# A change to a kernel

A Trainium2 kernel in raw Bass. Each change is traced through the code before it is run; then its result is given, and at the end why.

## The inputs

From the reference program:

~~~python
D_MODEL = 1024
BATCH = 1
SEQ = 1024
DEPTH = 1
DEC_BATCH = 8
DEC_SEQ = 4
PAST_LEN = 1024
PAGE_SIZE = 128
POOL_WIDTH = D_MODEL // 2
POOL_WINDOWS = (2, 4, 8, 16)
POOL_GROUP = POOL_WIDTH // len(POOL_WINDOWS)
POOL_HIST = max(POOL_WINDOWS) - 1
ATTN_WIDTH = D_MODEL - POOL_WIDTH
HEAD_DIM = 64
N_HEADS = ATTN_WIDTH // HEAD_DIM
IDX_HEADS = 4
IDX_DIM = 64
TOPK_MAX = 256
Q_BLOCK = 128
D_FF = 4 * D_MODEL
NORM_EPS = 1e-6
NEG_INF = -1e30
IN_SPLITS = (POOL_WIDTH, ATTN_WIDTH, ATTN_WIDTH, ATTN_WIDTH,
             IDX_HEADS * IDX_DIM, IDX_DIM, IDX_HEADS)
IN_WIDTH = sum(IN_SPLITS)
kernel_name = 'hymba_pool_dsa_hybrid_step'
_drawn_inputs = setup_inputs
def setup_inputs(seed: int = 0) -> dict:
    key = jax.random.key(seed)
    ks = jax.random.split(key, 20)
    n_pages = PAST_LEN // PAGE_SIZE
    n_used = DEC_BATCH * n_pages
    n_pool = (n_used * 5) // 4
    f32 = jnp.float32
    nrm = lambda k, s, sc=1.0: jax.random.normal(k, s, f32) * sc
    page_table = jax.random.permutation(ks[7], n_pool)[:n_used].reshape(DEC_BATCH, n_pages).astype(jnp.int32)
    return {
        'x_prompt': nrm(ks[0], (BATCH, SEQ, D_MODEL)),
        'x_sample': nrm(ks[1], (DEC_BATCH, DEC_SEQ, D_MODEL)),
        'cache_k': nrm(ks[2], (DEPTH, n_pool, PAGE_SIZE, N_HEADS, HEAD_DIM)),
        'cache_v': nrm(ks[3], (DEPTH, n_pool, PAGE_SIZE, N_HEADS, HEAD_DIM)),
        'cache_kidx': nrm(ks[4], (DEPTH, n_pool, PAGE_SIZE, IDX_DIM)),
        'state_pool': nrm(ks[5], (DEPTH, DEC_BATCH, POOL_HIST, POOL_WIDTH)),
        'page_table': page_table,
        'ln1': 1.0 + nrm(ks[8], (DEPTH, D_MODEL), 0.1),
        'w_in': nrm(ks[9], (DEPTH, D_MODEL, IN_WIDTH), D_MODEL ** -0.5),
        'w_pool': nrm(ks[10], (DEPTH, len(POOL_WINDOWS), POOL_GROUP, POOL_GROUP), POOL_GROUP ** -0.5),
        'pool_scale': 1.0 + nrm(ks[11], (DEPTH, POOL_WIDTH), 0.1),
        'w_out': nrm(ks[12], (DEPTH, D_MODEL, D_MODEL), D_MODEL ** -0.5),
        'ln2': 1.0 + nrm(ks[13], (DEPTH, D_MODEL), 0.1),
        'w_ff1': nrm(ks[14], (DEPTH, D_MODEL, D_FF), D_MODEL ** -0.5),
        'w_ff2': nrm(ks[15], (DEPTH, D_FF, D_MODEL), D_FF ** -0.5),
        'ln_f': 1.0 + nrm(ks[16], (D_MODEL,), 0.1),
    }
def setup_inputs(seed=0):
    import zlib
    import numpy as np
    out = dict(_drawn_inputs(seed))
    spreads = {}
    factors = {}
    for name, (base, spread) in spreads.items():
        noise = np.random.default_rng([zlib.crc32(name.encode()), seed]).standard_normal(out[name].shape)
        drawn = base * np.exp(spread * noise) if base else spread * noise
        out[name] = __import__('jax').numpy.asarray(drawn.astype(out[name].dtype))
    for name, factor in factors.items():
        out[name] = (out[name] * factor).astype(out[name].dtype)
    return out
~~~

## The kernel

This version passes the check below. Parts that the changes do not touch are left out, as marked.

~~~python
import concourse.bass as bass
from concourse import mybir
from contextlib import ExitStack
def hymba_pool_dsa_step(nc, x_prompt, x_sample, cache_k, cache_v, cache_kidx, state_pool, page_table,
                        ln1, w_in, w_pool, pool_scale, w_out, ln2, w_ff1, w_ff2, ln_f,
                        y_prompt, y_sample, k_prompt, v_prompt, kidx_prompt, pool_prompt,
                        k_sample, v_sample, kidx_sample, pool_sample):
    F = mybir.dt.float32
    R = mybir.dt.float32r
    I = mybir.dt.int32
    BF = mybir.dt.bfloat16
    U8 = mybir.dt.uint8
    ALU = mybir.AluOpType
    ACT = mybir.ActivationFunctionType
    P = 128
    NP, D = x_prompt.shape[1], x_prompt.shape[2]
    NB, TS = x_sample.shape[0], x_sample.shape[1]
    NS = NB * TS
    T = NP + NS
    KC = D // P
# ... lines 21 to 32 left out
    TOPK = min(256, NP // 4)
    NT = NP // P + 1
    QB = NP // P
# ... lines 36 to 42 left out
    PS = 4
# ... lines 44 to 54 left out
    C4 = AW // P
# ... lines 56 to 85 left out
    with ctx:
        base = (nc.sbuf_base + 31) // 32 * 32
        def at(name, off, shape, dt):
            return nc.alloc_sbuf_tensor_at(name, shape, dt, offset=base + off, align_bytes=16)
# ... lines 90 to 93 left out
        A_M = A_V + NT * AW * 4
        A_T = A_M + (moff[QB] + T) * 4
        A_W = A_T + KC * T * 4
# ... lines 97 to 106 left out
        sqjunk = [at(f"sqjunk{i}", A_T + D * (8 + 4 * i), [P, D], F) for i in range(2)]
# ... lines 108 to 110 left out
        kidx_rows = at("kidx_rows", A_K, [P, NB, NPG, DI], F)
        vchunk = at("vchunk", A_K + 2 * T * 4, [P, 2, T], F)
        xrow = at("xrow", A_V, [P, NT, D], F)
        vrow = at("vrow", A_V, [P, NT, AW], F)
        srel = at("srel", A_V, [P, SK], F)
        zqi = at("zqi", A_V + SK * 4, [P, 2, IH, NB * (NS + TS)], F)
        A_KT = A_V + (SK + 2 * IH * NB * (NS + TS)) * 4
        kidxT = at("kidxT", A_KT, [P, 2, NPG // 2 * PAGE], F)
        qswap = at("qswap", A_KT + NPG * PAGE * 4, [P, IH // 2, NS], F)
        XB = QB * P * 4
        xblk = [at(f"xblk{i}", A_K + i * T * 4 if i < C4 else A_V + (i - C4) * XB, [P, QB, P], F) for i in range(C4 + 1)]
        xslot = [m if m < C4 else m - C4 + 1 if m < KC - 1 else C4 for m in range(KC)]
        sqacc = at("sqacc", A_V + 2 * XB, [P, T], F)
        sqt = [at(f"sqt{i}", A_V + 2 * XB + T * 4 + i * TG[0][1] * 4, [P, TG[0][1]], F) for i in range(2)]
        assert 2 * XB + T * 4 + 2 * TG[0][1] * 4 <= (NT - 1) * AW * 4 and XB <= NP * 4
        xs_row = at("xs_row", A_M + AW * 4, [NS, D], F)
        score = at("score", A_M, [P, moff[QB] + T], F)
        SO = moff[QB]
        smask_r = at("smask_r", A_M + SO * 4, [P, T], R)
        chunk = [at(f"chunk{c}", A_Q + c * (16 + T) * 4 if c < 2 else A_K + 2 * T * 4 - (4 - c) * (16 + T) * 4,
                    [P, 16 + T], F) for c in range(C4)]
        pwork = [at("pwork0", A_Q + 2 * (16 + T) * 4, [P, 16 + T], F)]
        pooled = at("pooled", A_T, [P, C4, T], F)
        hist = at("hist", A_T, [NB * HIST, PW], F)
        RT = P * first_ranked
        qst = at("qst", A_T, [P, 2, IH, NP - RT], R)
        kst = at("kst", A_T + 2 * IH * (NP - RT) * 4, [P, NP], R)
        kirow = at("kirow", A_T + (2 * IH * (NP - RT) + NP) * 4, [P, NT, DI + IH], F)
        klow = at("klow", A_Q + 3 * T * 4, [P, NP], R)
        A_R = A_T + C4 * T * 4
        krow = at("krow", A_R, [P, 2, NT, P], F)
        pwork.append(at("pwork1", A_R + 2 * NT * P * 4, [P, 16 + T], F))
        A_U = A_R + 2 * NT * P * 4 + (16 + T) * 4
        UT = 16 + NS
        utail = at("utail", A_U, [UT, PW], F)
        ew = at("ew", A_U + PW * 4, [P, 2, NB, HIST + TS], F)
        assert A_T + (2 * IH * (NP - RT) + NP + NT * (DI + IH)) * 4 <= A_U + PW * 4
        assert A_U + PW * 4 + 2 * NB * (HIST + TS) * 4 <= A_T + KC * T * 4
        sjunk = [at("sjunk0", A_Q + 3 * (16 + T) * 4, [P, SK], BF),
                 at("sjunk1", A_Q + 3 * (16 + T) * 4 + SK * 2, [P, P * (QB - 1)], BF)]
# ... lines 151 to 161 stand in the diff
        assert (C4 + 1) * D * 4 <= (PS - 1) * PB
        pageT = at("pageT", A_V, [P, 2, BG, C4, PAGE], F)
        assert 2 * PB <= (NT - 1) * AW * 4
        zq = at("zq", A_M, [P, C4, NB, H, TS], F)
        sorow = at("sorow", A_M, [P, AW], F)
        sprob = at("sprob", A_M + C4 * NB * HQ * 4, [P, G, SK], F)
        sprobT = at("sprobT", A_M + (C4 * NB * HQ + G * SK) * 4, [P, G, NPG + 1, P], F)
        assert C4 * NB * HQ + G * SK <= moff[QB] and C4 * NB * HQ + G * (SK + (NPG + 1) * P) <= moff[QB] + T
        acc = at("acc", A_Q, [P, KC, T], F)
        HS = FG * T * 4
        hid_hi = [at(f"hid_hi{i}", A_V + 2 * i * HS, [P, FG, T], R) for i in range(2)]
        hid_lo = [at(f"hid_lo{i}", A_V + (2 * i + 1) * HS, [P, FG, T], R) for i in range(2)]
        stg = at("stg", A_V + 4 * HS, [P, 3, HT], F)
        TH = HK * HT * 4
        t_at = {"T2": 0, "T1": 1, "T3": 2, "T4": 3}
        t_hi = {n: at(f"hi_{n}", A_V + 2 * j * TH, [P, HK, HT], R) for n, j in t_at.items()}
        t_lo = {n: at(f"lo_{n}", A_V + (2 * j + 1) * TH, [P, HK, HT], R) for n, j in t_at.items()}
        t_f = {n: at(f"f_{n}", A_V + (2 * j + 1) * TH, [P, HK, HT], F) for n, j in t_at.items()}
        hid_d = nc.dram_tensor("hidden_dram", (DFF // P, P, T), F, kind="Internal").ap()
        hraw = [at("hraw0", A_V + 2 * HS, [P, FG, T], F), at("hraw1", A_X + XN, [P, FG, T], F),
                at("hraw2", A_X + XN + HS, [P, FG, T], F)]
        yrow = at("yrow", A_V, [P, NT - 1, D], F)
        ysrow = at("ysrow", A_V + 4 * HS, [NS, D], F)
        assert (NT - 1) * D * 4 <= 2 * HS and D * 4 <= 3 * HT * 4 and A_V + 4 * HS + 3 * HT * 4 <= A_W
        WB = KC * P * 4
        w_raw = [at(f"w_raw{s}", A_W + s * WB, [P, KC * P], F) for s in range(2)]
        w_hi = [at(f"w_hi{s}", A_W + (2 + s) * WB, [P, KC * P], R) for s in range(2)]
        w_lo = [at(f"w_lo{s}", A_W + (4 + s) * WB, [P, KC * P], R) for s in range(2)]
        u_sb = [at(f"u_sb{i}", A_W + 4 * WB + i * HT * 4, [P, HT], F) for i in (1, 0, 2)]
        wr = w_raw + [at(f"wr{2 + s}", A_W + (2 + s) * WB, [P, KC * P], F) for s in range(2)]
        wl_hi = [at(f"wl_hi{i}", A_X + 2 * i * WB, [P, KC * P], R) for i in range(FG)]
        wl_lo = [at(f"wl_lo{i}", A_X + (2 * i + 1) * WB, [P, KC * P], R) for i in range(FG)]
        ygT = at("ygT", A_X + XN, [P, KC, T], F)
        assert 2 * FG * WB <= XN
        ysqt = at("ysqt", A_W + 2 * WB, [P, 2, TG[0][1]], F)
        ysq = at("ysq", A_W + 4 * WB, [P, NT * P], F)
        small = [A_S]
        def sm(name, shape, dt=F):
            n = 4 if dt in (F, I) else 2
            size = n
# ... lines 202 to 225 left out
        assert C4 * NB * (HIST + TS) >= 2 * 4 * DH
# ... lines 227 to 244 left out
        nmx = sm("nmx", [P, 4])
        den = sm("den", [P, 2, H])
        rden = sm("rden", [P, 2, H])
        assert base + small[0] <= nc.sbuf_usable_end, (base + small[0], nc.sbuf_usable_end)
        bank = [ctx.enter_context(nc.psum_tensor(f"bank{b}", [P, 512], F)) for b in range(8)]
        plan, uses = {}, [0] * 8
        def take(name, b):
            plan[name] = (b, uses[b])
            uses[b] += 1
        for i in range(3):
            for k in range(KC):
                take(("xT", 1, i, k), 4 + k % 4)
        take("hist", 6)
        def plan_proj(n):
            for g in range(3):
                take(("proj", n, g), 3 * (n % 2) + g)
        def plan_rows(n):
            for i in range(3):
                take(("rows", n, i), 6 + i % 2)
        head_tiles = [(0, 0), (1, 0), (0, 1), (0, 2), (1, 1), (1, 2)]
        for q, (n, g) in enumerate(head_tiles):
            take(("proj", n, g), q % 4)
        plan_proj(2)
        plan_rows(N_KI)
        for b in range(NB):
            take(("kidxT", b), 3 + b % 2)
        for i in range(3):
            take(("ssc", i), i)
        scored = []
        for pair in range(0, len(ranked), 2):
            for h in range(IH):
                for j in ranked[pair:pair + 2]:
                    for hf, c in enumerate(range(0, P * (j + 1), 512)):
                        take(("score", j, h, hf), 5 + len(scored) % 3)
                        scored.append((j, h, hf, c, min(512, P * (j + 1) - c)))
        def mixed(b):
            return scored[6 * (b - 2):6 * (b - 1)] if 2 <= b < NB else scored[6 * (NB - 2):]
        for i in range(3):
            take(("ssum", i), 3 + i % 2)
        take("utail", 7)
        for n in range(3, N_OUT):
# ... lines 286 to 294 stand in the diff
        def n_half(j):
            return (P * (j + 1) + 511) // 512
        chunks = 0
        for u, (j, c) in enumerate(units):
            for hf in range(n_half(j)):
                for e in range(2):
                    take(("qk", 2 * u + e, hf), 2 * (chunks % 2) + e)
                chunks += 1
        turns = 0
        for i, (j, h) in enumerate(heads):
            for hf in range(n_half(j)):
                take(("pT", i, hf), 4 + turns % 2)
                turns += 1
        for q in range(NU // 2):
            take(("o", q), 6 + q % 2)
        def on_act(i, hf):
            return hf == 0 or i % 2 == 0
        KM = C4
        k_tiles = [(m, g) if g < 3 else None for m in range(KM) for g in range(4)]
        v_tiles = [(m, g) for m in range(KM, KC) for g in range(3)]
        v_upto = [min(G * NPG, (8 * t + 12) // 5) for t in range(len(v_tiles))]
        for g in range(G):
            for p in range(NPG):
                for j in range(BG):
                    take(("kT", g, p, j), 3 + (BG * p + j) % 3)
            for i in range(3):
                take(("sqk", g, i), i)
        for t in range(3 * KM):
            take(("proj", N_OUT + t // 3, t % 3), 6 + t % 2)
        for g in range(G):
            for i in range(3):
                take(("spT", g, i), 3 + i)
            take(("so", g), 7 - g)
            take(("soT", g), 7 - g)
        for m in range(KM, KC):
            for g in range(3):
                take(("proj", N_OUT + m, g), 3 * (m % 2) + g)
        take(("hs", 0), 7)
        take(("hs", 1), 6)
        take(("smp", 0), 6)
        take(("smp", 1), 7)
        take("smpT", 6)
        take(("R", 0), 7)
        take(("R", 1), 7)
        take(("hs", 2), 6)
        take(("R", 2), 7)
# ... lines 341 to 343 left out
        for i, g in first_tiles:
            take(("up", i, g), 3 * (i % 2) + g)
        bp, yp, xp_, dp = (6, 7), (1, 2), (4, 5), (0, 3)
        for pr in range(NPR):
            for name, pair in zip(PRODS, (bp, yp, xp_, dp, bp, dp, bp)):
                for s in range(2):
                    take((name, pr, s), pair[s])
            bp, yp, dp = yp, dp, bp
        for gi in range(NG - 1):
            for m in range(KC):
                for g in range(3):
                    take(("dn", gi, m, g), 3 * (m % 2) + g)
        LT = 4
        last_tiles = [(g, i, m) for g in range(3) for i in range(FG) for m in range(2)]
        for q in range(len(last_tiles)):
            take(("last", q), q % LT)
        for g in range(2):
            take(("ssqy", g), 7)
            for t in range(*TT[g]):
                for i in range(2):
                    take(("yT", t, i), 4 + (2 * t + i) % 3)
        for name, b in (((6, 0), 4), ((7, 0), 5), ((8, 0), 6), ((6, 1), 0), ((7, 1), 1), ((8, 1), 2)):
            take(("yT",) + name, b)
        take(("ssqy", 2), 7)
# ... lines 368 to 413 left out
        s_phi = sem("pool_high")
# ... lines 415 to 421 left out
        s_pg = [sem(f"page_loaded{s}") for s in range(PS)]
# ... lines 423 to 480 left out
        def _(sp):
# ... lines 482 to 514 left out
            def unit_load(i):
# ... lines 516 to 520 left out
                if PS <= i < PS + G * NPG:
                    wait_full(sp, ("kT", (i - PS) // NPG, (i - PS) % NPG, BG - 1))
                elif i >= PS:
                    sp.wait_ge(s_pv, i - PS + 1 - G * NPG)
                for j in range(BG):
                    pages_in(page[i % PS][:, j, :], src, g * BG + j, p, s_pg[i % PS])
# ... lines 527 to 610 left out
        def _(pool):
# ... lines 612 to 678 left out
            for u in range(2):
                for half, src in ((u, qiT[:, 0:2, NP:T]), (1 - u, qswap[:, :, :])):
# ... lines 681 to 717 left out
            def pool_part(c, i):
                src, es = chunk[c][:, :], ext[:, c]
                cur, ecur = (src, es) if i == 0 else (pwork[(i - 1) % 2][:, :], ew[:, (i - 1) % 2])
                if i == 0:
# ... lines 722 to 728 left out
                    did(nc.gpsimd.tensor_copy(ext[:, c, :, HIST:HIST + TS],
                                              src[:, 16 + NP:16 + T].rearrange("p (b t) -> p b t", b=NB)))
                    pool.wait_ge(s_pw, step[0])
                if i <= c:
                    lag = 1 << i
                    dst, edst = pwork[i % 2][:, :], ew[:, i % 2]
                    did(nc.gpsimd.tensor_tensor(dst[:, 16:16 + NP], cur[:, 16:16 + NP], cur[:, 16 - lag:16 - lag + NP], ALU.add))
# ... lines 736 to 738 left out
                else:
                    did(nc.gpsimd.tensor_tensor(cur[:, 16:32], cur[:, 16:32], rcnt[:, c, :], ALU.mult))
                    did(nc.gpsimd.tensor_copy(cur[:, 16 + NP:16 + T].rearrange("p (b t) -> p b t", b=NB),
# ... lines 742 to 783 left out
            for c in range(C4):
                for u in range(2):
                    nc.gpsimd.tensor_copy(zq[DH * u:DH * u + DH, c, :, 2 * c + u, :],
                                          qT[DH * u:DH * u + DH, c, NP:T].rearrange("p (b t) -> p b t", b=NB)).then_inc(s_zq, 1)
# ... lines 788 to 860 left out
        def _(act):
# ... lines 862 to 922 left out
            for u in range(2):
                r = slice(DI * u, DI * u + DI)
                nc.scalar.activation(qh[r, :, u, :], qiT[r, 0:2, RT:NP], ACT.Copy).then_inc(s_qhi, 1)
            wait_full(act, ("xT", 1, 2, KC - 1))
            act.dma_start(qswap[DI:2 * DI, :, :], qiT[0:DI, 0:2, NP:T]).then_inc(s_qsw, 16)
            act.dma_start(qswap[0:DI, :, :], qiT[DI:2 * DI, 0:2, NP:T]).then_inc(s_qsw, 16)
# ... lines 929 to 931 left out
            nc.scalar.activation(kst[0:DI, :], qiT[0:DI, 2, 0:NP], ACT.Copy).then_inc(s_kid, 1)
# ... lines 933 to 995 left out
                    act.wait_ge(s_krow[c % 2], (64 if c % 2 == 0 else 32))
                elif c == 0:
                    act.wait_ge(s_krow[0], 32)
                    act.wait_ge(s_wq, 1)
            def k_rows_store(c):
                for i in range(3):
                    wait_evac(act, ("rows", N_K + c, i))
                act.dma_start(kp_o[:, :, P * c:P * c + P], krow[:, c % 2, 0:NT - 1, :]).then_inc(s_krow[c % 2], 16)
                act.dma_start(ks_o[:, P * c:P * c + P], krow[0:NS, c % 2, NT - 1, :]).then_inc(s_krow[c % 2], 16)
            for c in range(C4):
                proj_count(N_U + c, chunk[c][:, 16:16 + T])
            for c in range(C4):
                if c == 0:
                    proj_count(N_V, vchunk[:, 0, :])
                    act.wait_ge(s_krow[0], 2 * 16)
                    evac("utail", utail[:, :], bank[7][0:UT, :])
                else:
                    if c >= 2:
                        wait_full(act, ("rows", N_V + c - 2, 2))
                    proj_count(N_V + c, vchunk[:, c % 2, :], vrow[:, :, P * (c - 1):P * c])
            act.wait_ge(s_pooled, C4)
            for c in range(C4):
                if c == 0:
                    proj_count(N_K, kT[:, 0, :], vrow[:, :, P * (C4 - 1):P * C4])
                    for i in range(3):
                        wait_evac(act, ("rows", N_V + C4 - 1, i))
                    act.dma_start(vp_o, vrow[:, 0:NT - 1, :]).then_inc(s_store, 16)
                    act.dma_start(vs_o, vrow[0:NS, NT - 1, :]).then_inc(s_store, 16)
                else:
                    k_rows_free(c - 1)
                    proj_count(N_K + c, kT[:, c, :], krow[:, (c - 1) % 2])
                    k_rows_store(c - 1)
            for c in range(C4):
                if c == C4 - 1:
                    while counted[0] < ROUNDS:
                        count()
                    act.wait_ge(s_acnt, NA * ROUNDS)
                if c == 0:
                    k_rows_free(C4 - 1)
                    proj_count(N_Q, qT[:, 0, :], krow[:, (C4 - 1) % 2])
                    k_rows_store(C4 - 1)
# ... lines 1037 to 1043 stand in the diff
                                         scale=pscale[:, c:c + 1]).then_inc(s_phi, 1)
            def pT_out(i):
                for hf in range(n_half(heads[i][0])):
                    if on_act(i, hf):
                        name = ("pT", i, hf)
                        w = min(512, P * (heads[i][0] + 1) - 512 * hf)
                        wait_full(act, name)
                        if i >= 2:
                            act.wait_ge(s_pvu, i // 2)
                        evac(name, probT[:, i % 2, 512 * hf:512 * hf + w], bank[plan[name][0]][:, 0:w])
            def exps(u):
                for i in (2 * u, 2 * u + 1):
                    j, h = heads[i]
                    act.wait_ge(s_nm, i + 1)
                    nc.scalar.activation(prob[:, i % 4, 0:P * (j + 1)], prob[:, i % 4, 0:P * (j + 1)], ACT.Exp,
                                         bias=nmx[:, i % 4:i % 4 + 1], scale=DH ** -0.5,
                                         accum_out=den[:, j % 2, h:h + 1]).then_inc(s_exp, 1)
            def o_share(q):
                ps = wait_full(act, ("o", q))
                if q >= 2:
                    act.wait_ge(s_olo, q - 1)
                v = ps[:, :].rearrange("p (c two n) -> p c two n", c=2, two=2)
                nc.scalar.activation(onorm[:, q % 2, :, :], v[:, :, 1, :], ACT.Copy).then_inc(s_osh, 1)
            def o_high(q):
                j, half = q // 2, q % 2
# ... lines 1069 to 1075 stand in the diff
                if u + 1 < NU:
                    exps(u + 1)
                if u % 2 == 0 and u >= 2:
                    o_share(u // 2 - 1)
                if u % 2 == 1 and u >= 3:
                    o_high((u - 3) // 2)
            o_share(NU // 2 - 1)
            o_high(NU // 2 - 1)
            act.wait_ge(s_pvu, NU)
            act.wait_ge(s_store, 2 * 16)
            def s_exp_(g):
                act.wait_ge(s_nm, len(heads) + g + 1)
                nc.scalar.activation(sprob[:, g, :], sprob[:, g, :], ACT.Exp, bias=nmx[:, g:g + 1], scale=DH ** -0.5,
                                     accum_out=den[:, g, 0:1]).then_inc(s_exp, 1)
            def h_out(m, g):
                n, (t0, w) = N_OUT + m, TG[g]
                evac(("proj", n, g), acc[:, m, t0:t0 + w], bank[plan[("proj", n, g)][0]][:, 0:w])
            def page_out(i):
                g, p = i // NPG, i % NPG
                for j in range(0, BG, 2):
                    name = ("kT", g, p, j)
                    evac(name, pageT[:, i % 2, j], bank[plan[name][0]][:, :].rearrange("p (c n) -> p c n", n=PAGE))
            page_out(0)
            h_out(*k_tiles[0])
            for i in range(G * NPG):
                if i + 1 < G * NPG:
                    page_out(i + 1)
                if i == NPG:
                    s_exp_(0)
                if i + 1 < G * NPG and k_tiles[i + 1]:
                    h_out(*k_tiles[i + 1])
            s_exp_(1)
            def spT_out(g):
                for i in (0, 2):
                    name = ("spT", g, i)
                    if i < 2:
                        evac(name, sprobT[:, g, 4 * i:4 * i + 4, :], bank[plan[name][0]][:, :].rearrange("p (t n) -> p t n", n=P))
                    else:
                        evac(name, sprobT[0:NS, g, NPG, :], bank[plan[name][0]][0:NS, 0:P])
            def soT_out(g):
# ... lines 1116 to 1125 left out
            def h_square(x):
                m, (t0, w) = x[0], TG[x[1]]
                w = min(w, NP - t0)
# ... lines 1129 to 1131 left out
                else:
                    a = sq_adds.index(x)
# ... lines 1134 to 1162 left out
            nc.scalar.activation(sqs[:, :, :], acc[:, :, NP:T], ACT.Square).then_inc(s_sqs, 1)
# ... lines 1164 to 1274 left out
        def _(dve):
# ... lines 1276 to 1337 left out
            for u in range(2):
                r = slice(DI * u, DI * u + DI)
                dve.wait_ge(s_qhi, u + 1)
                nc.vector.tensor_tensor(ql[r, :, u, :], qiT[r, 0:2, RT:NP], qh[r, :, u, :].bitcast(F),
                                        ALU.subtract).then_inc(s_qlo, 1)
            dve.wait_ge(s_kid, 1)
            nc.vector.tensor_tensor(klow[0:DI, :], qiT[0:DI, 2, 0:NP], kst[0:DI, :].bitcast(F), ALU.subtract).then_inc(s_klo, 1)
# ... lines 1345 to 1444 left out
                after(1 if i > ND else 0)
                step(nc.vector.tensor_scalar(junk[0:r, i % 2, 0:n], v, thr[0:r, i:i + 1], 0.0, ALU.is_lt, ALU.add,
                                             accum_out=cnt[0:r, i:i + 1]))
            after(0)
            step(nc.vector.tensor_tensor(lack[:, a_cols], cnt[:, a_cols], lim[:, a_cols], ALU.is_le))
            step(nc.vector.tensor_tensor(thr[:, a_cols], thr[:, a_cols], th[:, a_cols], ALU.subtract))
            after(0)
            step(nc.vector.tensor_tensor(thr[:, a_cols], thr[:, a_cols], lack[:, a_cols], ALU.mult))
            after(0)
            step(nc.vector.tensor_tensor(thr[:, a_cols], thr[:, a_cols], th[:, a_cols], ALU.add))
            step(nc.vector.tensor_copy(thr[:, 0:ND], th[:, 0:ND]))
            after(0)
            step(nc.vector.tensor_tensor(thr[:, :], thr[:, :], sgn[:, :], ALU.mult))
            for i, j in enumerate(search):
                v, r, n = rows_of(j)
                step(nc.vector.tensor_scalar(v, v, sgn[0:r, i:i + 1], None, ALU.mult))
            dve.wait_ge(s_pooled, C4)
            dve.wait_ge(s_pst, (NB + 2) * 16)
            def mask(j, part):
                i = search.index(j)
                v, r, n = rows_of(j)
                after(0)
                if part == 0:
                    if j > ranked[0]:
                        dve.wait_ge(s_mask, j - ranked[0])
                    step(nc.vector.tensor_scalar(flag[0:r, 0:n], v, thr[0:r, i:i + 1], 0.0, ALU.is_gt, ALU.add,
                                                 accum_out=cnt[0:r, i:i + 1]))
                    step(nc.vector.tensor_scalar(eq[0:r, 0:n], v, thr[0:r, i:i + 1], None, ALU.is_equal))
                if part == 1:
                    step(nc.vector.tensor_scalar(need[0:r, i:i + 1], cnt[0:r, i:i + 1], -1.0, float(TOPK), ALU.mult, ALU.add))
                    step(nc.vector.tensor_tensor_scan(cum[0:r, 0:n], eq[0:r, 0:n], eq[0:r, 0:n], 0.0, ALU.add, ALU.max))
                if part == 2 and j > ranked[0]:
                    nc.vector.scalar_tensor_tensor(cum[0:r, 0:n], cum[0:r, 0:n], need[0:r, i:i + 1], eq[0:r, 0:n],
                                                   ALU.is_le, ALU.mult).then_inc(s_mrk, 1)
                elif part == 2:
                    step(nc.vector.scalar_tensor_tensor(cum[0:r, 0:n], cum[0:r, 0:n], need[0:r, i:i + 1], eq[0:r, 0:n],
                                                        ALU.is_le, ALU.mult))
                if part == 3:
                    step(nc.vector.tensor_tensor(cum[0:r, 0:n], cum[0:r, 0:n], flag[0:r, 0:n], ALU.add))
                if part == 4:
# ... lines 1485 to 1497 stand in the diff
            def masked(name, dst, mask, w, m):
                ps = wait_full(dve, name)
                nc.vector.tensor_tensor_reduce(out=dst, in0=ps[:, 0:w], in1=mask, scale=1.0, scalar=-3.0e38,
                                               op0=ALU.add, op1=ALU.max, accum_out=m).then_inc(freeof(name), 1)
            def logits(u):
                j, c = units[u]
                if c == 0 and j in ranked:
                    dve.wait_ge(s_mask, j - ranked[0] + 1)
                for hf in range(n_half(j)):
                    w = min(512, P * (j + 1) - 512 * hf)
                    m = moff[j] + 512 * hf
                    for i in (2 * u, 2 * u + 1):
                        if hf == 0 and i >= 4:
                            wait_full(dve, ("pT", i - 4, n_half(heads[i - 4][0]) - 1))
                        masked(("qk", i, hf), prob[:, i % 4, 512 * hf:512 * hf + w], score[:, m:m + w], w,
                               mx[:, i % 4, hf:hf + 1])
                        if hf == n_half(j) - 1:
                            for k in range(n_half(j)):
                                wait_evac(dve, ("qk", i, k))
                            if n_half(j) == 2:
                                nc.vector.tensor_scalar(nmx[:, i % 4:i % 4 + 1], mx[:, i % 4, 0:1], mx[:, i % 4, 1:2],
                                                        -DH ** -0.5, ALU.max, ALU.mult).then_inc(s_nm, 1)
                            else:
                                nc.vector.tensor_scalar(nmx[:, i % 4:i % 4 + 1], mx[:, i % 4, 0:1], -DH ** -0.5, None,
                                                        ALU.mult).then_inc(s_nm, 1)
            def pT_out(i):
                for hf in range(n_half(heads[i][0])):
                    if not on_act(i, hf):
                        name = ("pT", i, hf)
                        w = min(512, P * (heads[i][0] + 1) - 512 * hf)
                        ps = wait_full(dve, name)
                        if i >= 2:
                            dve.wait_ge(s_pvu, i // 2)
                        nc.vector.tensor_copy(probT[:, i % 2, 512 * hf:512 * hf + w], ps[:, 0:w]).then_inc(freeof(name), 1)
            rds = [0]
            def shares(q):
                j, half = q // 2, q % 2
                dve.wait_ge(s_exp, 4 * q + 4)
                nc.vector.reciprocal(rden[:, j % 2, 4 * half:4 * half + 4], den[:, j % 2, 4 * half:4 * half + 4]).then_inc(s_rd, 1)
                rds[0] += 1
            def o_norm(q):
                name = ("o", q)
                ps = wait_full(dve, name)
                dve.wait_ge(s_osh, q + 1)
                v = ps[:, :].rearrange("p (c two n) -> p c two n", c=2, two=2)
# ... lines 1543 to 1548 stand in the diff
                if c % 2 == 1:
                    shares(u // 2)
                if u + 2 < NU:
                    logits(u + 2)
                if c % 2 == 0 and u >= 2:
                    o_norm(u // 2 - 1)
                if j + ranked[0] + 1 <= QB:
                    if c < 3:
                        mask(j + ranked[0] + 1, c)
            o_norm(NU // 2 - 1)
            def s_logits(g):
                for i in range(3):
                    w = 512 if i < 2 else NS
                    masked(("sqk", g, i), sprob[:, g, 512 * i:512 * i + w], zero[:, 0:1].broadcast_to([P, w]), w,
                           mx[:, g, i:i + 1])
                for i in range(3):
                    wait_evac(dve, ("sqk", g, i))
                nc.vector.reduce_max(mx[:, 2 + g, 0:1], mx[:, g, 0:3], mybir.AxisListType.X).then_inc(s_sx, 1)
                dve.wait_ge(s_sx, g + 1)
                nc.vector.tensor_scalar(nmx[:, g:g + 1], mx[:, 2 + g, 0:1], -DH ** -0.5, None, ALU.mult).then_inc(s_nm, 1)
            dve.wait_ge(s_store, 2 * 16)
            def page_out(i):
                g, p = i // NPG, i % NPG
                for j in range(1, BG, 2):
                    name = ("kT", g, p, j)
                    ps = wait_full(dve, name)
                    nc.vector.tensor_copy(pageT[:, i % 2, j], ps[:, :].rearrange("p (c n) -> p c n", n=PAGE)).then_inc(freeof(name), 1)
            for i in range(G * NPG):
                page_out(i)
                if i == NPG:
                    s_logits(0)
            s_logits(1)
            for g in range(G):
                name = ("spT", g, 1)
                ps = wait_full(dve, name)
                nc.vector.tensor_copy(sprobT[:, g, 4:8, :], ps[:, :].rearrange("p (t n) -> p t n", n=P)).then_inc(freeof(name), 1)
                dve.wait_ge(s_exp, len(heads) + g + 1)
                nc.vector.reciprocal(rden[:, g, 0:1], den[:, g, 0:1]).then_inc(s_rd, 1)
                rds[0] += 1
                dve.wait_ge(s_rd, rds[0])
            def s_norm(g):
# ... lines 1590 to 1593 left out
            def h_add(x):
                t0, w = TG[x[1]]
                w = min(w, NP - t0)
                a = sq_adds.index(x)
                dve.wait_ge(s_sqd, sq_order.index(x) + 1)
# ... lines 1599 to 1635 left out
            nc.vector.tensor_tensor(acc[:, :, NP:T], ps[:, 0:KC * NS].rearrange("p (k t) -> p k t", t=NS), acc[:, :, NP:T],
                                    ALU.add).then_inc(freeof("smpT"), 1)
            dve.wait_ge(s_sqs, 1)
            nc.vector.tensor_reduce(sqacc[:, NP:T], sqs[:, :, :].rearrange("p k t -> p t k"), mybir.AxisListType.X,
# ... lines 1640 to 1778 left out
        def _(pe):
# ... lines 1780 to 1856 left out
            def sample_own(b):
                if b == 0:
                    begin(pe, ("ssc", 2))
                for h in range(IH):
                    last = mm(bank[2][NS * h:NS * h + NS, 0:NS], zqi[0:DI, 0, h, NS * b:NS * b + NS], qiT[0:DI, 2, NP:T],
# ... lines 1862 to 1871 left out
            pe.wait_ge(s_kl[0], 16 * NPG)
            kidx_T(0)
            pe.wait_ge(s_kl[1], 16 * NPG)
            kidx_T(1)
            pe.wait_ge(s_zqi, 5)
            for b in range(2):
                wait_evac(pe, ("kidxT", b))
                sample_pages(b)
                sample_own(b)
            pe.wait_ge(s_kid, 1)
            pe.wait_ge(s_kid_dma, 16)
            pe.wait_ge(s_qst, 4 * 16)
            for b in range(2, NB):
                pe.wait_ge(s_kl[b], 16 * NPG)
                kidx_T(b)
                prompt_scores(mixed(b)[0:2])
                wait_evac(pe, ("kidxT", b))
                sample_pages(b)
                prompt_scores(mixed(b)[2:4])
                sample_own(b)
                prompt_scores(mixed(b)[4:6])
            prompt_scores(mixed(NB))
            for i in range(3):
                wait_evac(pe, ("ssc", i))
            for i in range(3):
                w = 512 if i < 2 else NS
                ps = begin(pe, ("ssum", i))
                mm(ps[0:NS, 0:w], hsum[:, :], srel[:, 512 * i:512 * i + w], True, True).then_inc(fullof(("ssum", i)), 1)
            def u_rows(c):
                for g in range(3):
                    wait_evac(pe, ("proj", N_U + c, g))
                ps = begin(pe, "utail") if c == 0 else bank[plan["utail"][0]]
                last = nc.tensor.transpose(ps[0:UT, P * c:P * c + P], chunk[c][:, 16 + T - UT:16 + T], ident[:, :])
                last.then_inc(s_ut if c < C4 - 1 else fullof("utail"), 1)
            for n in range(3, N_OUT):
                src = None
                if N_V < n <= N_K:
                    src = vchunk[:, (n - 1 - N_V) % 2, :]
                elif N_K < n <= N_Q:
                    src = kT[:, n - 1 - N_K, :]
# ... lines 1912 to 1918 stand in the diff
                    ps = begin(pe, name)
                    mm(ps[:, 0:w], wpool[:, c, :], pooled[:, c, t0:t0 + w], True, True).then_inc(fullof(name), 1)
            def qk(u, halves=(0, 1)):
                j, c = units[u]
                for hf in [x for x in halves if x < n_half(j)]:
                    w = min(512, P * (j + 1) - 512 * hf)
                    for e in range(2):
                        r0 = DH * e
                        name = ("qk", 2 * u + e, hf)
                        ps = begin(pe, name)
                        mm(ps[:, 0:w], qT[r0:r0 + DH, c, P * j:P * j + P],
                           kT[r0:r0 + DH, c, 512 * hf:512 * hf + w], True, True).then_inc(fullof(name), 1)
            def p_T(i):
                j, h = heads[i]
                pe.wait_ge(s_exp, i + 1)
                for hf in range(n_half(j)):
                    ps = begin(pe, ("pT", i, hf))
                    for k in range(4 * hf, min(4 * hf + 4, j + 1)):
                        last = nc.tensor.transpose(ps[:, P * (k - 4 * hf):P * (k - 4 * hf) + P],
                                                   prob[:, i % 4, P * k:P * k + P], ident[:, :])
                    last.then_inc(fullof(("pT", i, hf)), 1)
            def pv(u):
                j, c = units[u]
                name = ("o", u // 2)
                ps = begin(pe, name) if c % 2 == 0 else bank[plan[name][0]]
                c0 = 2 * P * (c % 2)
                for i in (2 * u, 2 * u + 1):
                    for hf in range(n_half(j)):
                        wait_evac(pe, ("pT", i, hf))
                for k in range(j + 1):
                    for e in range(2):
                        h = 2 * c + e
                        last = mm(ps[DH * e:DH * e + DH, c0:c0 + P], vrow[:, k, DH * h:DH * h + DH],
                                  probT[:, e, P * k:P * k + P], k == 0, k == j)
                last.then_inc(s_pvu, 1)
            def spread_T(q):
                pe.wait_ge(s_rb, q + 1)
                ps = bank[plan[("o", q)][0]]
                for c in range(2):
                    c0 = 2 * P * c + P
                    last = nc.tensor.transpose(ps[:, c0:c0 + P],
                                               rdenb[:, q % 2, 2 * c:2 * c + 2, :].rearrange("p e d -> p (e d)"), ident[:, :])
                last.then_inc(fullof(("o", q)), 1)
            for c in range(C4):
                for g in range(3):
# ... lines 1964 to 1971 stand in the diff
                if early:
                    qk(u + 2, (0,))
                p_T(2 * u + 1)
                if early:
                    qk(u + 2, (1,))
                elif u + 2 < NU:
                    qk(u + 2)
                if u % 2 == 0 and u >= 2:
                    spread_T(u // 2 - 1)
                pv(u)
            spread_T(NU // 2 - 1)
            pe.wait_ge(s_rep, G * H + 1)
            pe.wait_ge(s_mask, NR)
            def page_T(i):
                g, p = i // NPG, i % NPG
                pe.wait_ge(s_pg[i % PS], 16 * BG * (i // PS + 1))
                for j in range(BG):
                    ps = begin(pe, ("kT", g, p, j))
                    for c in range(C4):
                        last = nc.tensor.transpose(ps[:, P * c:P * c + P], page[i % PS][:, j, P * c:P * c + P], ident[:, :])
                    last.then_inc(fullof(("kT", g, p, j)), 1)
            def sqk(i):
                g, p = i // NPG, i % NPG
                b = p // 4
                if p % 4 == 0:
                    begin(pe, ("sqk", g, b))
                c0 = PAGE * (p % 4)
                mm(bank[b][:, c0:c0 + PAGE], rep_r[:, g, :], smask_r[0:NS, PAGE * p:PAGE * p + PAGE], True, False)
                for c in range(C4):
                    for j in range(BG):
                        if c == 0:
                            wait_evac(pe, ("kT", g, p, j))
                        last = mm(bank[b][HQ * j:HQ * j + HQ, c0:c0 + PAGE],
                                  zq[:, c, g * BG + j, :, :].rearrange("p h t -> p (h t)"),
                                  pageT[:, i % 2, j, c, :], False, c == C4 - 1)
                if p % 4 == 3:
                    last.then_inc(full[b], 1)
                if p == NPG - 1:
                    begin(pe, ("sqk", g, 2))
                    mm(bank[2][:, 0:NS], rep_r[:, g, :], smask_r[0:NS, NPG * PAGE:SK], True, False)
                    for c in range(C4):
                        for j in range(BG):
                            last = mm(bank[2][HQ * j:HQ * j + HQ, 0:NS],
                                      zq[:, c, g * BG + j, :, :].rearrange("p h t -> p (h t)"), kT[:, c, NP:T],
# ... lines 2016 to 2026 left out
            def s_pv_(i):
# ... lines 2028 to 2034 left out
                pe.wait_ge(s_pg[v % PS], 16 * BG * (v // PS + 1))
                for j in range(BG):
                    last = mm(ps[HQ * j:HQ * j + HQ, :], sprobT[:, g, p, HQ * j:HQ * j + HQ], page[v % PS][:, j, :],
# ... lines 2038 to 2050 left out
            def out_tile(m, g, part):
# ... lines 2052 to 2056 left out
                if part == 0:
# ... lines 2058 to 2064 left out
                    w = min(w, NP - t0)
                if part == 1 and g == 2:
                    mm(ps[:, NP - t0:w], wh[:, 0, :], cc_hi[:, 0, NP:T], False, False)
                for k in range(C4, KC) if part == 0 else range(C4):
                    h = NP - t0 if part == 1 and g == 2 and k == 0 else w
# ... lines 2070 to 2074 left out
            def h_sums(g):
                ps = begin(pe, ("hs", g))
                pe.wait_ge(s_one, 1)
                pe.wait_ge(s_sqa, sq_adds.index((KC - 1, g)) + (1 if g < 2 else 2))
# ... lines 2079 to 2265 left out
~~~

## The check

Each version is built for the chip and then run in the instruction-level simulator with its race detector on. The run must end, and the outputs must be finite and agree with the reference within bounds. A version can fail by a data race, a semaphore race, a deadlock, NaN or inf, wrong values, a read of memory that it has not written, or a refusal by the build. The simulator fills memory that was never written with NaN and refuses most reads of bytes that still belong to an earlier tile.

## Change 1, to the kernel above

~~~diff
--- before.py
+++ after.py
@@ -151,11 +151,12 @@
         assert A_Q + 3 * (16 + T) * 4 + SK * 2 + P * (QB - 1) * 2 <= A_K + 2 * T * 4 - 2 * (16 + T) * 4
         cum = at("cum", A_R + 2 * NT * P * 4, [P, SK], F)
         eq = at("eq", A_U, [P, SK], BF)
-        prob = at("prob", A_T, [P, 4, NP], F)
-        probT = at("probT", A_T + 4 * NP * 4, [P, 2, NP], F)
+        prob = at("prob", A_T + C4 // 2 * T * 4, [P, 4, NP], F)
+        probT = at("probT", A_T, [P, 2, NP], F)
+        assert 2 * NP <= C4 // 2 * T
         PB = BG * AW * 4
         page = [at(f"page{i}", A_T + (KC * T * 4 - PB if i == 0 else PB * (i - 1)), [P, BG, AW], F) for i in range(PS)]
-        assert 6 * NP * 4 <= KC * T * 4 - PB and (PS - 1) * PB + C4 * NS * 4 <= KC * T * 4 - PB
+        assert C4 // 2 * T * 4 + 4 * NP * 4 <= KC * T * 4 - PB and (PS - 1) * PB + C4 * NS * 4 <= KC * T * 4 - PB
         sampT = at("sampT", A_T + (PS - 1) * PB, [P, C4, NS], F)
         w_att = at("w_att", A_T, [P, C4, D], F)
         smp_sb = at("smp_sb", A_T + C4 * D * 4, [P, D], F)
@@ -286,9 +287,10 @@
             plan_proj(n)
             if N_V < n <= N_Q:
                 plan_rows(n - 1)
-        for c in range(C4):
+        pool_turn = (2, 3, 0, 1)
+        for c, b in zip(pool_turn, ((0, 1, 2), (3, 4, 5), (4, 5, 6), (7, 6, 7))):
             for g in range(3):
-                take(("pool", c, g), 3 * (c % 2) + g)
+                take(("pool", c, g), b[g])
         heads = [(j, h) for j in range(QB) for h in range(H)]
         units = [(j, c) for j in range(QB) for c in range(C4)]
         NU = len(units)
@@ -1037,7 +1039,7 @@
                 else:
                     proj_count(N_Q + c, qT[:, c, :])
             act.wait_ge(s_psc, C4)
-            for c in range(C4):
+            def pool_high(c):
                 for g, (t0, w) in enumerate(TG):
                     ps = wait_full(act, ("pool", c, g))
                     nc.scalar.activation(cc_hi[:, c, t0:t0 + w], ps[:, 0:w], ACT.Identity,
@@ -1069,7 +1071,10 @@
                 wait_evac(act, ("o", q))
                 nc.scalar.activation(cc_hi[:, C4 + 2 * half:C4 + 2 * half + 2, P * j:P * j + P], onorm[:, q % 2, :, :],
                                      ACT.Copy).then_inc(s_ohi, 1)
+            for c in pool_turn[0:3]:
+                pool_high(c)
             exps(0)
+            pool_high(pool_turn[3])
             for u in range(NU):
                 pT_out(2 * u)
                 pT_out(2 * u + 1)
@@ -1485,13 +1490,15 @@
                     nc.vector.tensor_scalar(v, cum[0:r, 0:n], -NEG, NEG, ALU.mult, ALU.add).then_inc(s_mask, 1)
             for part in range(5):
                 mask(ranked[0], part)
-            for c in range(C4):
+            def pool_low(c):
                 for g, (t0, w) in enumerate(TG):
                     name = ("pool", c, g)
-                    dve.wait_ge(s_phi, 3 * c + g + 1)
+                    dve.wait_ge(s_phi, 3 * pool_turn.index(c) + g + 1)
                     nc.vector.scalar_tensor_tensor(cc_lo[:, c, t0:t0 + w], bank[plan[name][0]][:, 0:w], pscale[:, c:c + 1],
                                                    cc_hi[:, c, t0:t0 + w].bitcast(F), ALU.mult,
                                                    ALU.subtract).then_inc(freeof(name), 1)
+            pool_low(2)
+            pool_low(3)
             dve.wait_ge(s_mask01, 2 * first_ranked)
             dve.wait_ge(s_krow[0], 6 * 16)
             dve.wait_ge(s_krow[1], 4 * 16)
@@ -1543,6 +1550,8 @@
                 nc.vector.tensor_tensor(onorm[:, q % 2, :, :], v[:, :, 0, :], onorm[:, q % 2, :, :], ALU.mult).then_inc(freeof(name), 1)
             logits(0)
             logits(1)
+            pool_low(0)
+            pool_low(1)
             for u, (j, c) in enumerate(units):
                 pT_out(2 * u)
                 pT_out(2 * u + 1)
@@ -1912,7 +1921,7 @@
                 proj(n, src)
                 if N_U < n <= N_V:
                     u_rows(n - 1 - N_U)
-            for c in range(C4):
+            def pool_mm(c):
                 pe.wait_ge(s_pooled, c + 1)
                 for g, (t0, w) in enumerate(TG):
                     name = ("pool", c, g)
@@ -1964,8 +1973,12 @@
                     wait_evac(pe, ("proj", N_Q + c, g))
             for i in range(3):
                 wait_evac(pe, ("rows", N_V + C4 - 1, i))
+            pool_mm(2)
+            pool_mm(3)
             qk(0)
             qk(1)
+            pool_mm(0)
+            pool_mm(1)
             for u in range(NU):
                 p_T(2 * u)
                 early = n_half(units[u][0]) == 2 and u + 2 < NU
~~~

### Trace

1. The hunks, in order.
- SBUF map: `prob` moves to `A_T + C4 // 2 * T * 4`, `probT` moves to `A_T`. One assert is added and one changed.
- Plan: pool order (2,3,0,1) on banks (0,1,2), (3,4,5), (4,5,6), (7,6,7).
- ACT: the pool loop becomes `pool_high(c)`. It is called for 2, 3, 0, then `exps(0)`, then for 1. It increments `s_phi`.
- DVE: `pool_low(c)` waits on `3 * pool_turn.index(c) + g + 1`. 2 and 3 run before the `s_krow` waits, 0 and 1 after `logits(1)`.
- PE: `pool_mm(c)` is called for 2 and 3 before `qk(0)`, and for 0 and 1 after `qk(1)`.

2. Byte map relative to A_T, with T=1056, NP=1024, C4=4, NT=9.
- `pooled[c]` is at 4224c: chunks 0 and 1 cover 0..8448, chunks 2 and 3 cover 8448..16896.
- `krow` covers 16896..26112, and `pwork1`/`cum` start at 26112.
- A_U is 30400 (`eq`).
- New `probT` is 0..8192. New `prob` is 8448..24832.
- New assert 1: 2048 <= 2112 holds.
- HQ=32 rows and BG*HQ=128 give BG=4, so PB=8192. Assert 2: 24832 <= 33792-8192 = 25600 holds. The `sampT` term is 24576+512 = 25088 <= 25600.
- No total grows and neither view overlaps the other.

3. Could `logits(0)` overwrite pooled chunks 2 and 3 before PE has read them? DVE runs `pool_low(2)` and `pool_low(3)` first, waiting on `s_phi` 1..6. ACT gives those after `wait_full(act, ("pool", c, g))`, which PE's matmul raises on completion. All six reads are therefore finished before the first `prob` write, which closes it.

4. Could `prob` overwrite `krow` while its stores run? Old `prob` ended at 16384, so slots 2 and 3 now reach krow. The lines `dve.wait_ge(s_krow[0], 6 * 16)` and `dve.wait_ge(s_krow[1], 4 * 16)` stand before `logits(0)`. For parity 1, the stores of chunks 1 and 3 give 4*16. For parity 0, an earlier 32 (ACT's `s_krow[0], 2 * 16`) plus 64 gives 6*16. These are full counts, as the Trainium skill's DMA page requires for completion. ACT rewrites `prob` only in `exps`, behind `s_nm` from DVE, so it inherits that order.

5. Could `probT` overwrite pooled chunks 0 and 1? The first writer is `pT_out(0)`, on ACT. Before it ACT has run `pool_high(0)` and `pool_high(1)`, with full waits for all six tiles. DVE's own `pT_out` follows `pool_low(0)` and `pool_low(1)`, which wait on `s_phi` 7..12. It closes on both writers.

6. Does the count in `pool_mm` still mean the right chunk? `pe.wait_ge(s_pooled, c + 1)` waits for 3 for chunk 2, 4 for chunk 3, then 1 and 2, already met. The production order is not printed in full, but 3 and 4 cover chunks 2 and 3 under the same meaning as before, and 4 covers every chunk.

7. Does each bank's planned order equal the order in which PE issues? Bank by bank:
- bank 0: (2,0), qk0; bank 1: (2,1), qk1.
- bank 2: (2,2), qk2; bank 3: (3,0), qk3.
- bank 4: (3,1), (0,0), pT0; bank 5: (3,2), (0,1), pT1.
- bank 6: (0,2), (1,1), o0; bank 7: (1,0), (1,2), o1.

PE issues pool 2, 3, qk(0), qk(1), pool 0, 1, then the p_T calls and pv. `chunks` gives unit 0 banks 0,1 and unit 1 banks 2,3, so every list matches. Each pool tile has one `freeof` increment, by DVE.

8. Is there a cycle in the waits?
- PE `pool_mm(2)` and `pool_mm(3)` need projection and rows evacuations on ACT, which come before `pool_high`.
- ACT `pool_high(2)` and `pool_high(3)` then run, and DVE frees banks 0..5.
- PE `qk(0)` and `qk(1)` need banks 0..3, all freed by those two calls.
- PE `pool_mm(0)` needs banks 4 and 5 (freed by `pool_low(3)`) and bank 6 (rows, evacuated earlier). ACT `pool_high(0)` needs only this.
- DVE `logits(0)` and `logits(1)` need full qk0..3 and no pT, since the wait is for i >= 4. They give `s_nm` 1..4.
- ACT `exps(0)` needs `s_nm` 2 only.
- PE (1,0) takes bank 7, free of rows. PE (1,1) needs (0,2) evacuated: `pool_low(0)` g=2 at `s_phi` 9, given before `exps(0)`.
- PE (1,2) needs (1,0) evacuated. ACT `pool_high(1)` g=0 gives `s_phi` 10 without waiting for (1,2), and DVE `pool_low(1)` g=0 frees bank 7. PE then issues (1,2).

The chain ends. Afterwards `p_T(0)` needs `s_exp` 1 and bank 4 freed by `pool_low(0)`, both available.

9. Do the `s_phi` values pair with the right tiles? ACT's order is 2,3,0,1 with three tiles each. Chunk 2 gets 1..3, chunk 3 gets 4..6, chunk 0 gets 7..9, chunk 1 gets 10..12. `pool_turn.index` gives 0, 1, 2, 3 for them. One engine makes every increment, in a strict FIFO.

10. Is there a PSUM collision? The Trainium skill's PSUM page forbids two engines on one bank and quadrant at once, even reading. DVE reads a pool bank only after ACT's increment for that tile, while ACT may already read the next tile. Adjacent tiles in ACT's order are on banks 0,1,2,3,4,5,4,5,6,7,6,7. Each reuse (4, 5, 6, 7) waits for PE's new write, hence for DVE's free. No pair meets.

11. Steady loop, middle trip u=10: `prob` slots `i % 4` and `probT` slots `i % 2` keep their guards, the pT full wait for i-4 and `s_pvu` at i//2. Both are tied to slots, not addresses. `mask` continues in `cum` at 26112 and `eq` at 30400, above 24832. The address of `flag` is left out, but of the joint `prob`/`probT` range only 24576..24832 is new, and that lies inside `krow[1]`.

12. Pages now alias differently. page0 at 25600 is clear of `prob`. page1 at 0..8192 used to lie on `prob` slots 0 and 1, and now lies on `probT`, last read by `pv(NU-1)`. page2 (8192..16384) and page3 (16384..24576) lie on `prob`, last read by the final `p_T`. Does the load of page1 wait for the last pv? The first loads' waits in `unit_load` or around it are left out. A wait on `s_pvu` at NU before page1 would cover everything. A wait on the last transpose would leave page1 racing with `pv`. No printed line decides it.

13. `sampT` (24576..25088) overlaps the last 256 bytes of `prob`. It holds sample attention results, made after the page phase, while the last `prob` reads are PE transposes ahead of `page_T` in program order. It closes through the `so`/`soT` chain on PE.

14. Late results: `cc_lo` for chunks 0 and 1 is now written after `logits(1)`. o0 on bank 6 and o1 on bank 7 cannot begin until (1,1) and (1,2) are freed, so all pool work ends well before the `out_tile` reads. `pool_high` uses `pscale` after the same `s_psc` wait. Operand shapes and engines are unchanged, so the build has nothing new to refuse.

15. Weighing: the order, banks, counts and aliases all close in the printed code. The riskiest new access is `logits(0)` writing `prob` over pooled chunks 2 and 3 and over `krow`, closed by `pool_low(2)`, `pool_low(3)` and the two `s_krow` waits. The remaining doubt is the unprinted wait before page1, whose failure would be a data race. The forecast is a pass.

Verdict before the run: it passes the check (chance of passing: 80 in 100).

### Result

The version passed the check. It also gave the right result on a Trainium2 chip.

## Why change 1 passed

A near version read memory that it had not written, or went out of bounds:

~~~text
RuntimeError: Attempt to read data for sbuf tensor pooled_84 (id: 41) accessed memory that's potentially conflicting with
  - prob_98 (line 89, 
~~~

From that version to this one (the hunks that bear on the fault; one other is left out):

~~~diff
--- before.py
+++ after.py
@@ -152,9 +152,10 @@
         cum = at("cum", A_R + 2 * NT * P * 4, [P, SK], F)
         eq = at("eq", A_U, [P, SK], BF)
-        prob = at("prob", A_T, [P, 4, NP], F)
-        probT = at("probT", A_T + 4 * NP * 4, [P, 2, NP], F)
+        prob = at("prob", A_T + C4 // 2 * T * 4, [P, 4, NP], F)
+        probT = at("probT", A_T, [P, 2, NP], F)
+        assert 2 * NP <= C4 // 2 * T
         PB = BG * AW * 4
         page = [at(f"page{i}", A_T + (KC * T * 4 - PB if i == 0 else PB * (i - 1)), [P, BG, AW], F) for i in range(PS)]
-        assert 6 * NP * 4 <= KC * T * 4 - PB and (PS - 1) * PB + C4 * NS * 4 <= KC * T * 4 - PB
+        assert C4 // 2 * T * 4 + 4 * NP * 4 <= KC * T * 4 - PB and (PS - 1) * PB + C4 * NS * 4 <= KC * T * 4 - PB
         sampT = at("sampT", A_T + (PS - 1) * PB, [P, C4, NS], F)
         w_att = at("w_att", A_T, [P, C4, D], F)
@@ -287,7 +288,8 @@
             if N_V < n <= N_Q:
                 plan_rows(n - 1)
-        for c in range(C4):
+        pool_turn = (2, 3, 0, 1)
+        for c, b in zip(pool_turn, ((0, 1, 2), (3, 4, 5), (4, 5, 6), (7, 6, 7))):
             for g in range(3):
-                take(("pool", c, g), ((0, 1, 2), (3, 4, 5), (4, 5, 6), (7, 6, 7))[c][g])
+                take(("pool", c, g), b[g])
         heads = [(j, h) for j in range(QB) for h in range(H)]
         units = [(j, c) for j in range(QB) for c in range(C4)]
@@ -1492,10 +1494,10 @@
                 for g, (t0, w) in enumerate(TG):
                     name = ("pool", c, g)
-                    dve.wait_ge(s_phi, 3 * c + g + 1)
+                    dve.wait_ge(s_phi, 3 * pool_turn.index(c) + g + 1)
                     nc.vector.scalar_tensor_tensor(cc_lo[:, c, t0:t0 + w], bank[plan[name][0]][:, 0:w], pscale[:, c:c + 1],
                                                    cc_hi[:, c, t0:t0 + w].bitcast(F), ALU.mult,
                                                    ALU.subtract).then_inc(freeof(name), 1)
-            pool_low(0)
-            pool_low(1)
+            pool_low(2)
+            pool_low(3)
             dve.wait_ge(s_mask01, 2 * first_ranked)
             dve.wait_ge(s_krow[0], 6 * 16)
@@ -1549,6 +1551,6 @@
             logits(0)
             logits(1)
-            pool_low(2)
-            pool_low(3)
+            pool_low(0)
+            pool_low(1)
             for u, (j, c) in enumerate(units):
                 pT_out(2 * u)
@@ -1972,10 +1974,10 @@
             for i in range(3):
                 wait_evac(pe, ("rows", N_V + C4 - 1, i))
+            pool_mm(2)
+            pool_mm(3)
+            qk(0)
+            qk(1)
             pool_mm(0)
             pool_mm(1)
-            qk(0)
-            qk(1)
-            pool_mm(2)
-            pool_mm(3)
             for u in range(NU):
                 p_T(2 * u)
~~~

The riskiest point is the late read of `pooled`. PE runs `qk(0)` and `qk(1)` before the last two `pool_mm` calls, so DVE's `logits` may write `prob` while two pooled chunks are still needed.

By the code, `pooled` chunk c starts 4224c bytes past `A_T`. The late chunks are now 0 and 1, bytes 0..8448, and `prob` starts at `A_T + C4 // 2 * T * 4`, which is byte 8448, so the two are disjoint. Chunks 2 and 3 do lie under `prob`, but `pool_low(2)` and `pool_low(3)` precede `logits(0)` on DVE, and their `s_phi` waits follow the finished matmuls. `probT` covers 0..8192, and `pT_out` starts after `pool_high` of both late chunks.

The near version kept `prob` at `A_T` and read chunks 2 and 3 late. There `logits(1)` writes slot 2 at 8192..8704 and slot 3 at 12288..12800, over chunks 2 (8448..12672) and 3. The message names a read of `pooled_84` against `prob_98`. The message names no chunk, so the reader is `pool_mm(2)` or `pool_mm(3)`, the only `pooled` reads that PE issues after `qk(0)` and `qk(1)` there. The rule comes from the check and the message: most reads of bytes that now belong to another tensor are refused, and this one was.

The trace in hindsight. The forecast was right. Step 2's byte map with steps 3 and 5 decides it, though no step asks outright whether `prob` can reach the late chunks 0 and 1; its numbers (0..8448 against 8448..24832) answer that. Step 15 says "`logits(0)` writing `prob` over pooled chunks 2 and 3 and over `krow`", and is false in its last part: `logits(0)` writes slots 0 and 1, at 8448..8960 and 12544..13056, which lie over chunks 2 and 3 but not over `krow`. `krow` starts at 16896 and is first reached by slot 2 (16640..17152) in `logits(1)`. The `s_krow` waits precede both. Step 15's "all close in the printed code" is false too: step 12 left page1's load wait open because its lines are left out. The passing run found no race there. Step 6 (`s_pooled` order) and step 13 (the `sampT` writer) also rested on left-out lines.

To carry over. When matmuls are moved past the first writers of a buffer that aliases their input, lay the byte range of each late-read chunk against each slot those writers fill. For chunks read early, find the wait that puts the read before the write.
